# A change to a kernel

A Trainium2 kernel in raw Bass. Each change is traced through the code before it is run; then its result is given, and at the end why.

## The inputs

From the reference program:

~~~python
D_MODEL = 1024
BATCH = 1
SEQ = 512
DEPTH = 1
N_META = 16
BLOCK = 128
N_PAD = BLOCK - N_META
EPS = 1e-6
N_BRANCH = 4
SB_DIM = 64
SB_HEADS = D_MODEL // 128
SB_W = SB_HEADS * SB_DIM
RET_QK = 64
RET_V = 128
RET_HEADS = D_MODEL // 256
RET_QK_W = RET_HEADS * RET_QK
RET_V_W = RET_HEADS * RET_V
RW_DIM = 64
RW_HEADS = D_MODEL // 128
RW_W = RW_HEADS * RW_DIM
RW_W_LORA = 64
RW_A_LORA = 64
RW_V_LORA = 32
RW_G_LORA = 128
RW_IN = 3 * RW_W + RW_W_LORA + RW_A_LORA + RW_G_LORA
RW_LN_EPS = 64e-5
SW_DIM = 64
SW_QH = D_MODEL // 128
SW_KVH = SW_QH // 4
SW_G = SW_QH // SW_KVH
SW_Q_W = SW_QH * SW_DIM
SW_KV_W = SW_KVH * SW_DIM
WINDOW = 128
D_FF = 4 * D_MODEL
IN_SIZES = (SB_W, SB_W, SB_W,
            RET_QK_W, RET_QK_W, RET_V_W, RET_V_W,
            RW_IN,
            SW_Q_W, SW_KV_W, SW_KV_W,
            N_BRANCH * D_MODEL)
N_IN = 3 * SB_W + 2 * RET_QK_W + 2 * RET_V_W + RW_IN + SW_Q_W + 2 * SW_KV_W + N_BRANCH * D_MODEL
def setup_inputs(seed: int = 0) -> dict:
    key = jax.random.key(seed)
    keys = list(jax.random.split(key, 40))
    f32 = jnp.float32
    D = D_MODEL
    def nrm(shape, scale):
        return jax.random.normal(keys.pop(), shape, f32) * scale
    def gain(shape):
        return 1.0 + nrm(shape, 0.05)
    return {
        'x': nrm((BATCH, SEQ, D), 1.0),
        'meta': nrm((N_META, D), 1.0),
        'norm1_g': gain((DEPTH, D)),
        'w_in': nrm((DEPTH, D, N_IN), D ** -0.5),
        'rw_mu': jax.random.uniform(keys.pop(), (DEPTH, RW_IN), f32),
        'rw_w0': jax.random.uniform(keys.pop(), (DEPTH, RW_W), f32, -6.0, -1.0),
        'rw_w2': nrm((DEPTH, RW_W_LORA, RW_W), 0.5 * RW_W_LORA ** -0.5),
        'rw_a0': nrm((DEPTH, RW_W), 0.5),
        'rw_a2': nrm((DEPTH, RW_A_LORA, RW_W), 0.5 * RW_A_LORA ** -0.5),
        'rw_g2': nrm((DEPTH, RW_G_LORA, RW_W), RW_G_LORA ** -0.5),
        'rw_kk': 1.0 + nrm((DEPTH, RW_W), 0.1),
        'rw_ka': 1.0 + nrm((DEPTH, RW_W), 0.1),
        'rw_rk': nrm((DEPTH, RW_HEADS, RW_DIM), 0.1),
        'rw_ln_g': gain((DEPTH, RW_W)),
        'rw_ln_b': nrm((DEPTH, RW_W), 0.02),
        'rw_v0': nrm((DEPTH - 1, RW_W), 0.5),
        'rw_v1': nrm((DEPTH - 1, D, RW_V_LORA), D ** -0.5),
        'rw_v2': nrm((DEPTH - 1, RW_V_LORA, RW_W), 0.5 * RW_V_LORA ** -0.5),
        'sw_qn_g': gain((DEPTH, SW_DIM)),
        'sw_kn_g': gain((DEPTH, SW_DIM)),
        'sw_sink': nrm((DEPTH, SW_QH), 0.5),
        'p_sb': nrm((DEPTH, SB_W, D), SB_W ** -0.5),
        'p_ret': nrm((DEPTH, RET_V_W, D), RET_V_W ** -0.5),
        'p_rw': nrm((DEPTH, RW_W, D), RW_W ** -0.5),
        'p_sw': nrm((DEPTH, SW_Q_W, D), SW_Q_W ** -0.5),
        'w_o': nrm((DEPTH, D, D), D ** -0.5),
        'norm2_g': gain((DEPTH, D)),
        'w_up': nrm((DEPTH, D, D_FF), D ** -0.5),
        'w_down': nrm((DEPTH, D_FF, D), 0.5 * D_FF ** -0.5),
    }
def setup_inputs(seed=0):
    import zlib
    import numpy as np
    out = dict(_drawn_inputs(seed))
    spreads = {}
    factors = {'rw_w2': 8.0,
     'rw_kk': 2.827,
     'rw_ln_g': 4.39,
     'rw_ln_b': 8.0,
     'sw_qn_g': 8.0,
     'sw_kn_g': 8.0,
     'sw_sink': 8.0,
     'norm2_g': 2.855}
    for name, (base, spread) in spreads.items():
        noise = np.random.default_rng([zlib.crc32(name.encode()), seed]).standard_normal(out[name].shape)
        drawn = base * np.exp(spread * noise) if base else spread * noise
        out[name] = __import__('jax').numpy.asarray(drawn.astype(out[name].dtype))
    for name, factor in factors.items():
        out[name] = (out[name] * factor).astype(out[name].dtype)
    return out
~~~

## The kernel

This version passes the check below. Parts that the changes do not touch are left out, as marked.

~~~python
from contextlib import ExitStack
import numpy as np
import concourse.bass as bass
from concourse import mybir
ALU = mybir.AluOpType
ACT = mybir.ActivationFunctionType
AX = mybir.AxisListType
F32 = mybir.dt.float32
F32R = mybir.dt.float32r
P = 128
D = 1024
KD = D // P
T = 512
NB = T // P
N_META = 16
MB = 32
L = MB + T
# ... lines 18 to 23 left out
RWH = 8
RETH = 4
SWH = 8
CH = 64
NCHUNK = 1 + T // CH
LEVELS = 6
NEG = -1.0e30
# ... lines 31 to 38 stand in the diff
SB_E = 3
RET_FILL = [(2, 1)] * 5
RET_POST_FILL = [(0, 1), (1, 2), (1, 2), (2, 2)]
# ... lines 42 to 48 left out
def gate_jobs(br):
    return [("gate", br, i) for i in range(KD)]
# ... lines 51 to 54 left out
SPILLED = ("rgate", "bq", "bk", "bv", "bg", "dq", "dk", "bdv")
PHASE_A = [("bq", t, 0) for t in range(2)] + [("bk", t, 0) for t in range(2)] + \
          [("rgate", BRANCH_RW, i) for i in range(KD)] + \
          [("bv", 0, b) for b in range(NB + 1)] + [("bg", 0, 0)] + \
          [("bdv", 0, b) for b in range(NB + 1)] + \
          [("bg", t, 0) for t in range(1, 4)] + \
          [("dq", t, 0) for t in range(4)] + [("dk", 0, 0)] + \
          [("ak", t, 0) for t in range(4)] + [("aq", t, 0) for t in range(4)]
PHASE_B = av_jobs("av") + proj_jobs(BRANCH_RW) + gate_jobs(BRANCH_SB)
PHASE_D = proj_jobs(BRANCH_SB) + gate_jobs(BRANCH_RET)
PHASE_E = proj_jobs(BRANCH_RET) + gate_jobs(BRANCH_SW)
# ... lines 66 to 71 left out
JOBS = (PHASE_C + PHASE_A + PHASE_B + PHASE_D + PHASE_E + proj_jobs(BRANCH_SW) + PHASE_O + up_jobs(0) +
        down_jobs(0) + up_jobs(1) + down_jobs(1))
JOB_NO = {j: n for n, j in enumerate(JOBS)}
def units_of(job):
# ... lines 76 to 78 left out
    if kind in ("aq", "ak", "bq", "bk", "bg", "dq", "dk"):
        base = {"aq": AQ, "ak": AK, "bq": BQ, "bk": BK, "bg": BG, "dq": DQ, "dk": DK}[kind]
        return [("w_in", base + a)]
    if kind in ("av", "bv"):
        base = {"av": AV, "bv": BV}[kind]
        return [("w_in", base + 2 * a), ("w_in", base + 2 * a + 1)]
    if kind == "bdv":
        return [("w_in", BV + 2), ("w_in", BV + 3), ("w_in", DV)]
    if kind in ("gate", "rgate"):
# ... lines 88 to 96 left out
UNITS, UNIT_NO, LAST_JOB = [], {}, {}
for _n, _j in enumerate(JOBS):
    for _u in units_of(_j):
        if _u not in UNIT_NO:
# ... lines 101 to 111 left out
SPILL_NO = {n: i for i, n in enumerate(n for n, j in enumerate(JOBS) if j[0] in SPILLED)}
# ... lines 113 to 176 left out
def build(nc, x, meta, weights, lora, consts, params, gain, out):
    with ExitStack() as ctx:
# ... lines 179 to 239 left out
        C1 = place("rw_c1", [P, RWH, CH], at=at)
# ... lines 241 to 250 left out
        gate_t = place("gate_t", [P, KD, T], at=at)
# ... lines 252 to 283 left out
        rq = place("ret_q", [P, 2, T], at=at)
        rk = place("ret_k", [P, 2, L], at=at)
        rvm = place("ret_vm", [MB, T], at=at)
        assert at[0] <= top
        at = [region]
        rg = place("ret_g", [P, 4, T], at=at)
# ... lines 290 to 297 left out
        rv = place("ret_v", [P, NB, T], at=at)
# ... lines 299 to 308 left out
        dq = place("sw_q", [P, 4, T], at=at)
        dk = place("sw_k", [P, L], at=at)
        dv = place("sw_v", [P, NB, P], at=at)
# ... lines 312 to 326 left out
        pst = ctx.enter_context(nc.psum_tensor("pst", [P, 8, 512], F32))
        def scratch(name, shape):
            return nc.dram_tensor("wait_" + name, shape, F32).ap()
        spill = {"rgate": scratch("gate", (P, KD, T)), "bq": scratch("ret_q", (P, 2, T)),
# ... lines 331 to 354 left out
        tanh_done = sem("tanh_done")
# ... lines 356 to 362 left out
        c1_done = [sem("c1_done0"), sem("c1_done1")]
        c1_copied = [sem("c1_copied0"), sem("c1_copied1")]
# ... lines 365 to 375 left out
        yf_ready, yh_ready, yl_ready = sem("yf_ready"), sem("yh_ready"), sem("yl_ready")
        spill_copied = sem("spill_copied")
        spill_out = [sem("spill_out0"), sem("spill_out1")]
        gates_in, ret_qk_in, sw_in = sem("gates_in"), sem("ret_qk_in"), sem("sw_in")
        ret_g_in, ret_v_in = sem("ret_g_in"), sem("ret_v_in")
        out_done = sem("out_done")
        job_out = {k: sem(k + "_out") for k in
                   ("aq", "ak", "av", "gate", "proj", "wo", "up", "down")}
        gate_tanh = sem("gate_tanh")
# ... lines 385 to 387 left out
        z_done, z_ln, z_sp, z_spm, z_arg, z_a, z_am, o_done = (
            sem("z_done"), sem("z_ln"), sem("z_sp"), sem("z_spm"), sem("z_arg"),
            sem("z_a"), sem("z_am"), sem("o_done"))
# ... lines 391 to 393 left out
        rkt_done, rkd_ready, rs_done, rsc_ready, rkv_done, rstate, ro_done, ro_ready = (
            sem("rkt_done"), sem("rkd_ready"), sem("rs_done"), sem("rsc_ready"), sem("rkv_done"), sem("rstate"),
            sem("ro_done"), sem("ro_ready"))
# ... lines 397 to 463 left out
        br_order = [BRANCH_RW, BRANCH_SB, BRANCH_RET, BRANCH_SW]
        def y_count(br):
            return 4 * br_order.index(br)
# ... lines 467 to 473 left out
        def by_parity(b, g):
            h0, every = 4 * g, slice(0, rw_blocks[b][0])
            return [(every, every, slice(h0, h0 + 4, 2), 4 + 2 * g)] + \
                   [(to, at_, slice(h0 + 1, h0 + 4, 2), 5 + 2 * g) for to, at_ in turned(b)]
        def two(row):
            return row.rearrange("p (h d) -> p h d", h=2)
        def out_rows_of(b, h):
            return [at_ if h % 2 else to for to, at_ in turned(b)]
        rw_blocks = [(MB, 0)] + [(P, MB + P * b) for b in range(NB)]
        levels_of = [LEVELS - 1] + [LEVELS] * NB
        level0 = [sum(levels_of[:b]) for b in range(NB + 1)]
        block = ctx.enter_context(nc.Block())
        def run_after_rw(pieces, jobs, f):
            def g(name, *a):
                if name in f:
                    f[name](*a)
            g("reload_early")
            g("sb_prep")
            g("sb_keys")
            g("sb_z", 0)
            jobs(2)
            g("sb_soft", 0)
            jobs(NB - 2)
            g("sb_meta", 0)
            jobs(NB + 2)
            g("sb_values")
            for h in range(SBH):
                g("sb_mask", h)
                g("sb_sums", h)
                pieces(SB_FILL[h][0])
                g("sb_arg", h)
                if h + 1 < SBH:
                    g("sb_z", h + 1)
                    g("sb_soft", h + 1)
                g("sb_amask", h)
                pieces(SB_FILL[h][1])
                g("sb_o", h)
                if h % 4 == 3:
# ... lines 512 to 518 stand in the diff
            for b in range(NB + 1):
                g("ret_scores", b)
# ... lines 521 to 526 stand in the diff
                pieces(RET_FILL[b][1])
                g("sw_sum", b)
                g("sw_norm", b)
# ... lines 530 to 548 left out
            g("load_x2")
# ... lines 550 to 553 left out
            for b in range(NB):
# ... lines 555 to 557 left out
                g("norm2", b)
                if b:
                    g("norm2_turn", b - 1)
            g("up_early", 0)
            g("norm2_low", NB - 2)
            g("norm2_turn", NB - 1)
# ... lines 564 to 569 left out
        def _(sp):
            def token_block(b):
                sp.dma_start(xt[:, b, :], x[0, P * b:P * b + P, :]).then_inc(xb_in[b], 16)
            def weight_unit(u):
                sp.dma_start(raw[:, u % RAW_SLOTS, :], weights[u]).then_inc(raw_in[u % RAW_SLOTS], 16)
            token_block(0)
            sp.dma_start(cst[:, 0:P], consts[:, 0:P]).then_inc(turn_in, 16)
            sp.wait_ge(zeros_ready, 2)
            sp.dma_start(xm[MB - N_META:MB, :], meta).then_inc(x_in, 16)
# ... lines 579 to 582 left out
            sp.dma_start(par[:], params).then_inc(const_in, 16)
            for u in range(1, RAW_SLOTS):
                weight_unit(u)
            sp.dma_start(cst[:, P:NCONST], consts[:, P:NCONST]).then_inc(table_in, 16)
            sp.dma_start(lor[:], lora).then_inc(table_in, 16)
            def swap_halves(t):
                for to, at_ in ((slice(0, HD), slice(HD, P)), (slice(HD, P), slice(0, HD))):
                    sp.dma_start(sb_kx[t % 2][to, :].rearrange("p (a b) -> p a b", a=2),
# ... lines 591 to 596 stand in the diff
                if u == first_proj + 1:
                    sp.wait_ge(yl_ready, 4)
                    sp.wait_ge(*all_out("ak", ("ak", 3, 0)))
                    sp.wait_ge(*all_out("aq", ("aq", 3, 0)))
                    swap_halves(0)
                    swap_halves(1)
                if u in (first_proj + 5, first_proj + 7):
# ... lines 604 to 609 stand in the diff
                    sp.wait_ge(job_out["down"], 8 + 4 * c + b + 1)
                    sp.dma_start(out[0, P * b:P * b + P, T * c:T * c + T], x2[:, b, T * c:T * c + T])\
                        .then_inc(out_done, 16)
            sp.wait_ge(out_done, 16 * 2 * NB)
        @block.gpsimd
        def _(pool):
# ... lines 616 to 625 left out
            def sb_prep():
                pool.wait_ge(yl_ready, 4)
# ... lines 628 to 649 left out
            def sw_values():
                pool.wait_ge(yl_ready, 12)
                pool.wait_ge(zeros_ready, 4)
                nc.gpsimd.memset(dvmd[:], 0.0).then_inc(pool_step, 1)
                pool.wait_ge(pool_step, 2)
                for kv in range(2):
                    for j in range(4):
# ... lines 657 to 663 stand in the diff
                for _ in range(k):
                    n, part, parts = PIECES[piece[0]]
                    if part == parts - 1:
# ... lines 667 to 671 left out
            low(UNIT_NO[units_of(PHASE_C[-1])[0]] + W_SLOTS)
# ... lines 673 to 675 left out
            def level_mask(b, l):
                n, m = rw_blocks[b][0], chunks_of(b)[0][2]
                step = level0[b] + l
# ... lines 679 to 687 left out
            for b in range(NB + 1):
                fill = RW_FILL[b]
                level_mask(b, 0)
                level_mask(b, 1)
                pieces(fill["tok"] + fill["score"])
                for l in range(levels_of[b]):
                    if 1 <= l < levels_of[b] - 1:
                        level_mask(b, l + 1)
                    pieces(fill["c1"][l] + fill["tu"][l])
                pieces(fill["f"] + fill["wz"] + fill["mn"] + fill["end"])
# ... lines 698 to 703 left out
        def _(act):
# ... lines 705 to 724 left out
            def token_scale(b):
# ... lines 726 to 729 left out
                A(rs0[0:r, b:b + 1], rs0[0:r, b:b + 1], ACT.Exp, scale=-0.5).then_inc(rs_ready, 1)
# ... lines 731 to 756 left out
            def rw_prep(t):
# ... lines 758 to 762 left out
                A(halves(tt["LAM"][:]), pst[:, 4:6, 0:HL], ACT.Tanh, scale=0.5, bias=half_wa[:, t:t + 1])\
                    .then_inc(lora_act, 1)
                act.wait_ge(lora_done, 2 * t + 2)
                A(halves(tt["AA"][:]), pst[:, 6:8, 0:HL], ACT.Tanh, scale=0.5, bias=half_wa[:, 4 + t:5 + t])\
# ... lines 767 to 773 left out
                A(tt["E3"][:], tt["LG"][:], ACT.Exp, scale=-1.0).then_inc(e_ready, 1)
# ... lines 775 to 777 left out
                link(A(tt["RN"][:], tt["RN"][:], ACT.Ln, scale=2.0 ** 20))
                A(tt["RN"][:], tt["RN"][:], ACT.Exp, scale=-0.5, bias=float(10 * np.log(2.0))).then_inc(rn_ready, 1)
# ... lines 780 to 791 left out
            def spill_job(n):
                kind, a, b = JOBS[n]
                i, s = SPILL_NO[n], job_slot(n)
                one, buf = pst[:, 2 * s, :], stage[:, i % 2, :]
                if i >= 2:
                    act.wait_ge(spill_out[i % 2], 16 * (i // 2))
                func, scale, rows, to = ACT.Copy, 1.0, P, spill[kind]
                if kind == "bk" or kind == "dk":
                    src, n_ = pair(s), L
                    buf_in = halves(buf)
                    dst = to[:, a, :] if kind == "bk" else to
                else:
                    n_ = T
                    if kind == "rgate":
                        func, scale, dst = ACT.Tanh, 0.5, to[:, b, :]
                    elif kind in ("bv", "bdv"):
                        n_ = 2 * P if kind == "bv" else 3 * P
                        if b:
                            dst = to[:, b - 1, :]
                        else:
                            rows, dst = MB, spill[kind + "m"]
                    else:
                        dst = to[:, a, :]
                    src, buf_in = one[0:rows, 0:n_], buf[0:rows, 0:n_]
                A(buf_in, src, func, scale=scale).then_inc(spill_copied, 1)
                after_job(n)
                act.wait_ge(spill_copied, i + 1)
                act.dma_start(dst, buf[0:rows, 0:n_]).then_inc(spill_out[i % 2], 16)
            def reload_early():
                act.wait_ge(yl_ready, 4)
# ... lines 822 to 838 stand in the diff
                one, two = pst[:, 2 * s, :], pair(s)
                if kind in ("aq", "ak", "gate", "up") + SPILLED:
                    act.wait_ge(dense_done, n + 1)
# ... lines 842 to 844 left out
                if kind == "aq":
                    A(sb_q[:, a, :], one, ACT.Copy, scale=float(HD) ** -0.5).then_inc(job_out[kind], 1)
                elif kind == "ak":
                    A(halves(sb_k[:, a, :]), two, ACT.Copy).then_inc(job_out[kind], 1)
                elif kind == "gate":
# ... lines 850 to 856 stand in the diff
                        if not in_window[0]:
                            use_tables("natural_log_exp_and_others")
                elif kind == "up":
# ... lines 860 to 862 left out
                    A(ub[:, i % 2, :], one, ACT.Relu).then_inc(job_out[kind], 1)
                    act.wait_ge(job_out[kind], i + 1)
# ... lines 865 to 868 left out
            def sb_meta(grp):
                act.wait_ge(zm_done, grp + 1)
                link(A(sb_em[:], pst[:, 7, :], ACT.Abs))
                link(A(sb_em[:], sb_em[:], ACT.Exp, scale=-1.0))
# ... lines 873 to 875 left out
            def sb_prep():
                high(UNIT_NO[units_of(("av", 1, 0))[-1]] + 1)
                act.wait_ge(yl_ready, 4)
# ... lines 879 to 881 left out
            def sb_z(h):
# ... lines 883 to 887 left out
                A(e0, e0, ACT.Exp, scale=-1.0)
# ... lines 889 to 891 left out
                link(A(e1, e1, ACT.Exp, scale=-1.0))
                A(e1, e1, ACT.Ln, bias=1.0).then_inc(z_ln, 1)
            def sb_sums(h):
# ... lines 895 to 909 left out
            def sb_end(grp):
                for t in (2 * grp, 2 * grp + 1):
                    act.wait_ge(o_done, t + 1)
                    if t == 0:
                        assert PIECES[piece[0]][0] >= y_free(BRANCH_SB)
                        act.wait_ge(dense_done, y_free(BRANCH_SB))
# ... lines 916 to 921 stand in the diff
            def ret_out(b):
                if b:
                    act.wait_ge(ro_done, b)
# ... lines 925 to 931 left out
            def ret_norm(h):
                act.wait_ge(rss_done, h + 1)
                link(A(rsq[:, h % 2, :], pst[:, 4 + h % 2, :], ACT.Ln, scale=-1.0 / P, bias=EPS))
                A(rsq[:, h % 2, :], rsq[:, h % 2, :], ACT.Exp, scale=-0.5).then_inc(rrs_ready, 1)
                act.wait_ge(ry_ready, h + 1)
                if h == 0:
                    assert PIECES[piece[0]][0] >= y_free(BRANCH_RET)
                    act.wait_ge(dense_done, y_free(BRANCH_RET))
                A(y_hi[:, h, :], ro[:, h, :], ACT.Copy).then_inc(yh_ready, 1)
            def sw_square(i):
                n, src = (T, dq[:, i - 1, :]) if i else (L, dk[:])
                if i == 0:
                    act.wait_ge(sw_in, 48)
# ... lines 945 to 947 left out
            def sw_norm(i):
                sq = dsq[:, i % 2, 0:T if i else L]
                act.wait_ge(dss_done, i + 1)
                if i:
                    link(A(sq, pst[:, 3, :], ACT.Ln, scale=1.0 / HD, bias=EPS))
                else:
                    A(sq[:, 0:HL], pst[:, 1, 0:HL], ACT.Ln, scale=1.0 / HD, bias=EPS)
                    link(A(sq[:, HL:L], pst[:, 3, 0:HL], ACT.Ln, scale=1.0 / HD, bias=EPS))
                A(sq, sq, ACT.Exp, scale=-0.5).then_inc(drs_ready, 1)
            def sw_keys():
                act.wait_ge(dn_ready, 1)
                act.wait_ge(ro_done, NB)
                for kv in range(2):
                    own, other = slice(HD * kv, HD * kv + HD), slice(HD - HD * kv, P - HD * kv)
                    act.dma_start(dk2[other, kv, :], dk[own, :]).then_inc(dk2_in, 16)
            def sw_values():
                in_window[0] = True
                use_tables("exp_and_others")
                act.wait_ge(yl_ready, 12)
# ... lines 967 to 991 left out
            def load_x2():
                in_window[0] = False
                use_tables("natural_log_exp_and_others")
                act.wait_ge(yl_ready, y_count(BRANCH_SW) + 4)
                act.dma_start(x2[:], x[0].rearrange("(b p) d -> p b d", p=P)).then_inc(x2_in, 16)
            def merge_tile(k):
                if k == 0:
                    act.wait_ge(dense_done, JOB_NO[("gate", BRANCH_SW, KD - 1)] + 1)
                act.wait_ge(job_out["proj"], 3 * KD + k + 1)
                A(x_hi[:, k, :], merged[:, k, :], ACT.Copy, scale=0.5).then_inc(m_hi, 1)
            def norm2(b):
# ... lines 1003 to 1006 left out
                link(A(ss2[:, 1, b:b + 1], ss2[:, 0, b:b + 1], ACT.Ln, scale=1.0 / D, bias=EPS))
                A(ss2[:, 1, b:b + 1], ss2[:, 1, b:b + 1], ACT.Exp, scale=-0.5).then_inc(rs2_ready, 1)
            def norm2_turn(b):
                for k in range(KD):
                    if k % 4 == 0:
                        act.wait_ge(h2t_done, 2 * b + k // 4 + 1)
                    A(x_hi[:, k, P * b:P * b + P], norm2_psum(b, k), ACT.Copy, scale=PAR("norm2_g", k))\
# ... lines 1014 to 1017 left out
            A(WA[0:HD, :], WA[0:HD, :], ACT.Tanh).then_inc(tanh_done, 1)
            act.wait_ge(c_mixed, 2)
            A(SG[:], SG[:], ACT.Tanh, scale=0.5).then_inc(tanh_done, 1)
# ... lines 1021 to 1025 left out
            for b, (n, c0) in enumerate(rw_blocks):
                m = chunks_of(b)[0][2]
                act.wait_ge(tok_done, 4 * b + 1)
                A(FK[0:n, :, 0, :], pst[0:n, 4, :].rearrange("p (h d) -> p h d", h=RWH), ACT.Copy).then_inc(tok_act, 1)
                act.wait_ge(tok_done, 4 * b + 2)
                A(VT[0:n, :], pst[0:n, 5, :], ACT.Copy).then_inc(tok_act, 1)
# ... lines 1032 to 1042 stand in the diff
                    last = A(FK[to, hs, 1, :], two(pst[at_, bank, 0:128]), ACT.Copy)
                last.then_inc(f_copied[0], 1)
                act.wait_ge(wz_done, 2 * b + 2)
                for to, at_, hs, bank in by_parity(b, 1):
                    last = A(FK[to, hs, :, :], pst[at_, bank, 256:512].rearrange("p (h a d) -> p h a d", h=2, a=2),
                             ACT.Copy)
                last.then_inc(wz_ready[1], 1)
                pieces(fill["f"] + fill["wz"] + fill["mn"] + fill["end"])
# ... lines 1051 to 1065 left out
            for t in range(4):
                act.wait_ge(postv_done, t + 1)
                link(A(post["rs"][:], pst[:, 7 - 4 * (t % 2), :], ACT.Ln, scale=1.0 / HD, bias=RW_LN_EPS))
                A(post["rs"][:], post["rs"][:], ACT.Exp, scale=-0.5).then_inc(postr_ready, 1)
# ... lines 1070 to 1072 left out
                act.wait_ge(yf_ready, t + 1)
                A(y_hi[:, t, :], KR[:, t, 0, MB:L], ACT.Copy).then_inc(yh_ready, 1)
            run_after_rw(pieces, jobs, dict(
# ... lines 1076 to 1082 stand in the diff
            def link(ins):
                ins.then_inc(dve_step, 1)
                steps[0] += 1
# ... lines 1086 to 1167 left out
            def job(n):
# ... lines 1169 to 1173 left out
                if kind == "av":
                    cols = slice(2 * P * a, 2 * P * a + 2 * P)
                    if b == 0:
                        dve.wait_ge(yl_ready, 4)
                        V.tensor_copy(sb_vm[:, cols], pst[0:MB, 2 * s, 0:2 * P]).then_inc(job_out[kind], 1)
                    else:
                        V.tensor_copy(sb_v[:, b - 1, cols], pst[:, 2 * s, 0:2 * P]).then_inc(job_out[kind], 1)
                elif kind == "proj":
                    if a == br_order[0]:
                        dve.wait_ge(gates_in, 16)
                    else:
                        dve.wait_ge(gate_tanh, kind_no(n) // 4 - 1)
                    if a == br_order[0]:
                        V.scalar_tensor_tensor(out=merged[:, b, :], in0=gate_t[:, b, :], scalar=1.0, in1=one,
                                               op0=ALU.add, op1=ALU.mult).then_inc(job_out[kind], 1)
                    else:
                        link(V.scalar_tensor_tensor(out=one, in0=gate_t[:, b, :], scalar=1.0, in1=one,
                                                    op0=ALU.add, op1=ALU.mult))
                        V.tensor_tensor(merged[:, b, :], one, merged[:, b, :], ALU.add).then_inc(job_out[kind], 1)
                elif kind == "wo":
                    dve.wait_ge(x2_in, 16)
                    dst = x2[:, b, 2 * P * a:2 * P * a + 2 * P]
                    V.tensor_tensor(dst, pst[:, 2 * s, 0:2 * P], dst, ALU.add).then_inc(job_out[kind], 1)
                elif kind == "up":
                    i = kind_no(n)
                    r, q = ub[:, i % 2, :], usq[:, i % 2, :]
                    dve.wait_ge(job_out[kind], i + 1)
# ... lines 1201 to 1203 left out
                elif kind == "down":
                    c, kk = b
                    if kk == FH // 2 - 1:
                        dve.wait_ge(dense_done, n + 1)
                        for blk in range(NB):
                            dst = x2[:, blk, T * c:T * c + T]
                            V.tensor_tensor(dst, pst[:, down_bank(c, blk), :], dst, ALU.add)\
                                .then_inc(job_out["down"], 1)
            def sb_keys():
# ... lines 1213 to 1218 left out
            def sb_meta(grp):
# ... lines 1220 to 1222 left out
            def sb_soft(h):
# ... lines 1224 to 1230 left out
            def sb_sums(h):
# ... lines 1232 to 1246 left out
            def sb_end(grp):
                for t in (2 * grp, 2 * grp + 1):
                    dve.wait_ge(yh_ready, y_count(BRANCH_SB) + t + 1)
                    V.tensor_tensor(y_lo[:, t, :], pst[:, 1 + 2 * (t % 2), :], y_hi[:, t, :].bitcast(F32),
                                    ALU.subtract).then_inc(yl_ready, 1)
            def ret_gate():
                dve.wait_ge(ret_qk_in, 64)
                for t in range(2):
                    V.tensor_tensor(rqd[:, t, :].rearrange("p (b i) -> p b i", b=NB),
# ... lines 1256 to 1261 stand in the diff
                n = P if b else MB
                dve.wait_ge(rkt_done, b + 1)
                V.tensor_tensor(rkd[0:n], pst[0:n, 4, 0:2 * P].rearrange("p (h d) -> p h d", h=RETH),
# ... lines 1265 to 1285 left out
            def ret_norm(h):
# ... lines 1287 to 1289 left out
                V.scalar_tensor_tensor(out=y, in0=y, scalar=0.5, in1=rg[:, h, :], op0=ALU.mult, op1=ALU.mult)\
                    .then_inc(ry_ready, 1)
                dve.wait_ge(yh_ready, y_count(BRANCH_RET) + h + 1)
                V.tensor_tensor(y_lo[:, h, :], y, y_hi[:, h, :].bitcast(F32), ALU.subtract).then_inc(yl_ready, 1)
            def sw_norm(i):
                dve.wait_ge(drs_ready, i + 1)
                y = dq[:, i - 1, :] if i else dk[:]
# ... lines 1297 to 1299 left out
            def sw_keys():
                dve.wait_ge(dn_ready, 1)
                dve.wait_ge(ro_done, NB)
                for kv in range(2):
                    own = slice(HD * kv, HD * kv + HD)
                    V.tensor_copy(dk2[own, kv, :], dk[own, :]).then_inc(keys_copied, 1)
# ... lines 1306 to 1343 left out
            def sw_out(i):
# ... lines 1345 to 1348 left out
                dve.wait_ge(yh_ready, y_count(BRANCH_SW) + i - YSW_STEPS + (1 if i == YSW_STEPS else 2))
                V.tensor_tensor(y_lo[:, ts, cols], pst[:, 6, P:3 * P].rearrange("p (t q) -> p t q", t=2),
                                y_hi[:, ts, cols].bitcast(F32), ALU.subtract)\
                    .then_inc(*((ysw_ready, 1) if i < 2 * NB - 1 else (yl_ready, 4)))
                if i == YSW_STEPS:
                    dve.wait_ge(yh_ready, y_count(BRANCH_SW) + 2)
# ... lines 1355 to 1360 left out
            def norm2(b):
# ... lines 1362 to 1371 left out
            for b, (n, c0) in enumerate(rw_blocks):
# ... lines 1373 to 1377 left out
                for g in range(2):
                    for par_ in range(2):
                        dve.wait_ge(am_done, 4 * b + 2 * g + par_ + 1)
                        V.tensor_tensor(
                            AM[0:n, 4 * g + par_:4 * g + 4:2, :, 0:m],
                            pst[0:n, 4 + 2 * g + par_, :].rearrange("p (h q c) -> p h q c", h=2, q=4)[:, :, :, 0:m],
                            four(C("rw_mask", rows=n))[:, :, 0:m].unsqueeze(1).broadcast_to([n, 2, 4, m]),
# ... lines 1385 to 1390 stand in the diff
                        last_level = l == levels_of[b] - 1
                        added = x_ready[g] if last_level else x_added[g]
                        if l == 0:
                            dve.wait_ge(m_ready[g], step + 1)
                            V.tensor_tensor(XX[0:n, hs, 0:m], MM[0:n, step % 2, hs, 0:m], idb, ALU.add)\
                                .then_inc(added, 1)
                        else:
                            dve.wait_ge(u_done[g], step - b)
                            for to, at_, hp, bank in by_parity(b, g):
                                last = V.tensor_tensor(XX[to, hp, 0:m], XX[to, hp, 0:m],
                                                       two(pst[at_, bank, 256:384])[:, :, 0:m], ALU.add)
# ... lines 1402 to 1406 left out
                        V.transpose(TT[0:n, hs, 0:m], XX[0:n, hs, 0:m]).then_inc(x_ready[g], 1)
                dve.wait_ge(f_done, 2 * b + 2)
                for to, at_, hs, bank in by_parity(b, 1):
                    last = V.tensor_copy(FK[to, hs, 1, :], two(pst[at_, bank, 0:128]))
                last.then_inc(f_copied[1], 1)
                dve.wait_ge(wz_done, 2 * b + 1)
                for to, at_, hs, bank in by_parity(b, 0):
                    last = V.tensor_copy(FK[to, hs, :, :],
                                         pst[at_, bank, 256:512].rearrange("p (h a d) -> p h a d", h=2, a=2))
                last.then_inc(wz_ready[0], 1)
                for g in range(2):
                    ts = slice(2 * g, 2 * g + 2)
                    for ci, (_, col, _) in enumerate(chunks_of(b)):
                        c = 2 * b - 1 + ci if b else 0
                        bank = 4 + 2 * g + ci
                        dve.wait_ge(mn_done, 2 + 4 * (b - 1) + 2 * g + ci + 1 if b else g + 1)
                        gcb = GC[:, ts, c:c + 1].broadcast_to([P, 2, HD])
                        nps = pst[:, bank, 256:384].rearrange("p (h d) -> p h d", h=2)
# ... lines 1425 to 1428 left out
                        V.tensor_tensor(rr, rr, pst[:, bank, 0:128].rearrange("p (h d) -> p h d", h=2), ALU.add)
                        V.tensor_tensor(MD[:, ci, ts, :], pst[:, bank, 128:256].rearrange("p (h d) -> p h d", h=2),
# ... lines 1431 to 1451 left out
            for t in range(4):
# ... lines 1453 to 1463 left out
                dve.wait_ge(yh_ready, t + 1)
                if t == 0:
                    for i in range(2):
# ... lines 1467 to 1473 stand in the diff
        @block.tensor
        def _(pe):
            M = nc.tensor.matmul
# ... lines 1477 to 1487 left out
            def job_begin(n, emptied_before=True):
# ... lines 1489 to 1491 left out
                pe.wait_ge(lo_ready, UNIT_NO[units_of(JOBS[n])[-1]] + 1)
                return s
            def feature_job(job, cols, part=0, parts=1):
                n = JOB_NO[job]
                s = job_begin(n) if part == 0 else job_slot(n)
                u = UNIT_NO[units_of(job)[0]]
                for i, (c0, c1) in enumerate(cols):
# ... lines 1499 to 1502 left out
                    for k in ks:
                        if n == 0:
                            pe.wait_ge(hlo_ready, 4 + 4 * i + k // 4)
                        last = product3(pst[:, 2 * s + i, 0:c1 - c0],
                                        [((wslice(w_hi, u, k), wslice(w_lo, u, k)),
                                          (h_hi[:, k, c0:c1], h_lo[:, k, c0:c1]))], k == 0, k == KD - 1)
# ... lines 1509 to 1571 left out
            def job(n, part, parts):
# ... lines 1573 to 1590 left out
                elif kind == "proj":
                    s = job_begin(n)
                    pe.wait_ge(yl_ready, y_count(a) + 4)
# ... lines 1594 to 1609 left out
                elif kind == "up":
                    if a == 1 and b < 2:
                        pe.wait_ge(job_out["down"], 4)
# ... lines 1613 to 1623 left out
                elif kind == "down":
                    c, kk = b
                    pe.wait_ge(u_lo_ready, FH * a + 2 * kk + 2)
                    if kk == 0 and a == 1:
                        pe.wait_ge(job_out["down"], 8)
                    pe.wait_ge(lo_ready, u + 1)
                    us = u % W_SLOTS
                    for j in range(2):
                        f = 2 * kk + j
                        ws = slice(T * j, T * j + T)
                        for blk in range(NB):
                            if c == 0 and f == 0 and blk >= 2:
                                pe.wait_ge(job_out["up"], FH * (a + 1) + blk - NB + 1)
# ... lines 1637 to 1644 left out
            def sb_meta(grp):
# ... lines 1646 to 1652 left out
            SB_AT = [(4, 0), (5, 0), (6, 0), (5, 3 * P)]
            def sb_z(h):
# ... lines 1655 to 1658 left out
                for kb in range(NB):
                    if h and kb < 2:
                        pe.wait_ge(z_a, 2 * h - 1 + kb)
                    bank, c = SB_AT[kb]
# ... lines 1663 to 1671 left out
            def sb_arg(h):
# ... lines 1673 to 1675 left out
                def add(kb, first, mask, values):
                    bank, c = SB_AT[kb]
                    return M(pst[:, bank, c + first:c + SBW[kb]], mask, values, start=False, stop=True,
# ... lines 1679 to 1713 left out
            def sb_o(h):
# ... lines 1715 to 1718 left out
                if h % 4 == 1 and grp:
                    pe.wait_ge(yl_ready, y_count(BRANCH_SB) + 2 * grp)
                if h == 1:
                    pe.wait_ge(*all_out("av", ("av", 1, NB)))
                bank = 1 + 2 * (t % 2)
                for kb in range(NB):
                    for hh in (h - 1, h):
                        last = M(pst[sb_rows(hh), bank, P * kb:T], sb_v[:, kb, HD * hh:HD * hh + HD],
# ... lines 1727 to 1729 left out
            def sb_end(grp):
                pe.wait_ge(sb_vmd_ready, 16 * SBH)
                pe.wait_ge(zm_a, grp + 1)
                for h in range(4 * grp, 4 * grp + 4):
                    last = M(pst[sb_rows(h), 1 + 2 * (h // 2 % 2), :], sb_vmd[:, h, :], sb_em[:], start=False, stop=True)
                    if h % 2:
                        last.then_inc(o_done, 1)
            def ret_scores(b):
                n, c0 = rw_blocks[b]
# ... lines 1739 to 1745 stand in the diff
                    last = nc.tensor.transpose(pst[0:n, 4, P * t:P * t + P], rk[:, t, toks], ident)
                last.then_inc(rkt_done, 1)
                if b:
                    if b > 1:
                        pe.wait_ge(rsc_ready, 2 * (b - 1))
                    for h in range(RETH):
                        r = slice(HD * (h % 2), HD * (h % 2) + HD)
                        last = M(pst[:, 5 + h % 2, P * (h // 2):P * (h // 2) + P], rk[r, h // 2, toks],
                                 rq[r, h // 2, P * (b - 1):P * b], start=True, stop=True)
                    last.then_inc(rs_done, 1)
            def ret_out(b):
# ... lines 1757 to 1763 stand in the diff
                        last = M(pst[HD * (h % 2):HD * (h % 2) + HD, 4, 2 * P + P * (h // 2):3 * P + P * (h // 2)],
                                 rkd[0:n, h, :], vv[:, P * h:P * h + P], start=True, stop=True)
                    last.then_inc(rkv_done, 1)
                if b:
# ... lines 1768 to 1773 stand in the diff
                        o = pst[:, 7 if b % 2 else 1, P * h:P * h + P]
                        M(o, rv[:, b - 1, P * h:P * h + P], rsc[:, h, :], start=True, stop=False)
                        last = M(o, rsz[:, h, :], rqd[:, h // 2, P * (b - 1):P * b], start=False, stop=True)
# ... lines 1777 to 1790 left out
            def sw_scores(i):
# ... lines 1792 to 1800 left out
                for j in range(4):
# ... lines 1802 to 1804 left out
                    M(pst[:, 4 + j % 2, o:o + w], dq[r, h // 2, P * b:P * b + P],
# ... lines 1806 to 1808 left out
                for j in range(4):
                    h = 4 * kv + j
                    r = slice(HD * (h % 2), HD * (h % 2) + HD)
                    last = M(pst[:, 6 + j % 2, MB * (j // 2):MB * (j // 2) + MB], dq[r, h // 2, P * b:P * b + P],
# ... lines 1813 to 1829 left out
            def sw_out(i):
# ... lines 1831 to 1833 left out
                if i == 0:
                    pe.wait_ge(sw_in, 48)
# ... lines 1836 to 1858 left out
            def norm2_turn(b):
# ... lines 1860 to 1873 left out
            for b, (n, c0) in enumerate(rw_blocks):
# ... lines 1875 to 1905 left out
                for l in range(levels_of[b]):
                    step = level0[b] + l
                    for g in range(2 if l else 0):
# ... lines 1909 to 1914 left out
                        last.then_inc(c1_done[g], 1)
                    pieces(fill["c1"][l])
                    for g in range(2 if l else 0):
                        pe.wait_ge(c1_copied[g], step - b)
# ... lines 1919 to 1924 left out
                for g in range(2):
                    pe.wait_ge(x_ready[g], level0[b] + levels_of[b])
# ... lines 1927 to 2013 left out
            run_after_rw(pieces, jobs, dict(
                sb_meta=sb_meta, sb_z=sb_z, sb_arg=sb_arg, sb_o=sb_o, sb_end=sb_end, ret_scores=ret_scores,
# ... lines 2016 to 2044 left out
~~~

## The check

Each version is built for the chip and then run in the instruction-level simulator with its race detector on. The run must end, and the outputs must be finite and agree with the reference within bounds. A version can fail by a data race, a semaphore race, a deadlock, NaN or inf, wrong values, a read of memory that it has not written, or a refusal by the build. The simulator fills memory that was never written with NaN and refuses most reads of bytes that still belong to an earlier tile. The race detector takes semaphore waits and drains, with what follows from them, as order. Queue order serves between TensorE's matmuls and transposes, except in the row-tile case below; on another engine it does not order a compute instruction's write after an earlier compute instruction's read, whatever the distance. It also counts as data races, when nothing orders them, two engines on one PSUM bank and 32-partition quadrant, reads included; two matmuls from different row tiles of one tiling mode into one bank and quadrant; and two Pool instructions in which different Q7 cores both read or both write the same 16 partitions, the cores being counted from each operand's start partition. A wait on an engine's compute instruction covers its earlier compute instructions. Most reads of SBUF or PSUM bytes last written under another tensor's name are refused, padding included.

## Change 1, to the kernel above

~~~diff
--- before.py
+++ after.py
@@ -31,8 +31,8 @@
 AQ, AK, AV, BQ, BK, BV, BG, CIN, DQ, DK, DV, GZ = 0, 4, 8, 12, 14, 16, 20, 24, 38, 42, 43, 44
 CR, CK, CV, CWA, CG = 0, 4, 8, 12, 13
 BRANCH_SB, BRANCH_RET, BRANCH_RW, BRANCH_SW = 0, 1, 2, 3
-RW_FILL = [dict(tok=1, score=1, c1=[2, 1, 1, 1, 1], tu=[0, 1, 1, 2, 2], f=1, wz=1, mn=1, end=2)] + \
-          [dict(tok=1, score=1, c1=[2, 1, 1, 1, 1, 1], tu=[0, 2, 2, 2, 2, 2], f=1, wz=1, mn=1, end=3)] * NB
+RW_FILL = [dict(tok=1, score=0, c1=[3, 1, 1, 1, 1], tu=[0, 1, 1, 2, 2], f=1, wz=1, mn=1, end=2)] + \
+          [dict(tok=1, score=0, c1=[3, 1, 1, 1, 1, 1], tu=[0, 2, 2, 2, 2, 2], f=1, wz=1, mn=1, end=3)] * NB
 RW_PREP_FILL = [4, 8]
 RW_NORM_FILL = [2, 2, 2, 4]
 SB_FILL = [(2, 0)] * 7 + [(2, 2)]
@@ -512,7 +512,6 @@
                     g("sb_end", h // 4)
                 if h == 3:
                     g("sb_meta", 1)
-            g("reload_late")
             g("ret_prep")
             pieces(2)
             g("ret_gate")
@@ -521,6 +520,8 @@
                 pieces(RET_FILL[b][0])
                 g("ret_out", b)
                 g("sw_square", b)
+                if b == 0:
+                    g("ret_gate_low")
                 if b == NB:
                     g("ret_square", 0)
                     g("ret_square", 1)
@@ -591,6 +592,19 @@
                                  sb_k[at_, t, MB:].rearrange("p (a b) -> p a b", a=2)[:, :, P:2 * P])\
                         .then_inc(swap_in[t % 2], 16)
                     sp.dma_start(sb_qx[to, t % 2, :], sb_q[at_, t, P:T]).then_inc(swap_in[t % 2], 16)
+            def reload_late():
+                sp.wait_ge(o_done, 4)
+                for i in range(2):
+                    sp.wait_ge(spill_out[i], 16 * ((len(SPILL_NO) + 1 - i) // 2))
+                sp.dma_start(rk[:], spill["bk"]).then_inc(ret_qk_in, 16)
+                sp.dma_start(rq[:], spill["bq"]).then_inc(ret_qk_in, 16)
+                sp.dma_start(rvm[:, 0:2 * P], spill["bvm"]).then_inc(ret_qk_in, 16)
+                sp.dma_start(rvm[:, 2 * P:], spill["bdvm"][:, 0:2 * P]).then_inc(ret_qk_in, 16)
+                sp.dma_start(rv[:, :, 0:2 * P], spill["bv"]).then_inc(ret_v_in, 16)
+                sp.dma_start(rv[:, :, 2 * P:], spill["bdv"][:, :, 0:2 * P]).then_inc(ret_v_in, 16)
+                sp.dma_start(rg[:], spill["bg"]).then_inc(ret_g_in, 16)
+                for tile, kept in ((dk, spill["dk"]), (dq, spill["dq"]), (dv, spill["bdv"][:, :, 2 * P:])):
+                    sp.dma_start(tile[:], kept).then_inc(sw_in, 16)
             first_proj = UNIT_NO[("p", BRANCH_RW, 0)]
             for u in range(RAW_SLOTS, NU):
                 sp.wait_ge(lo_ready, u - RAW_SLOTS + 1)
@@ -604,6 +618,8 @@
                     t = (u - first_proj - 1) // 2
                     sp.wait_ge(z_done, 2 * (2 * t - 2))
                     swap_halves(t)
+                if u == UNIT_NO[("p", BRANCH_SB, 1)]:
+                    reload_late()
                 weight_unit(u)
             for c in range(2):
                 for b in range(NB):
@@ -657,7 +673,7 @@
                         pool.dma_start(dvmd[MB * j:MB * j + MB, kv, j, :], spill["bdvm"][:, 2 * P + HD * kv:2 * P + HD * kv + HD])\
                             .then_inc(sw_vmd_ready, 16)
             def ret_prep():
-                pool.wait_ge(yl_ready, 8)
+                pool.wait_ge(o_done, 4)
                 nc.gpsimd.memset(rsz[:], 0.0).then_inc(zeros_ready, 1)
             piece = [FIRST_PIECE[len(PHASE_C)]]
             def pieces(k):
@@ -822,17 +838,6 @@
                 for i in range(2):
                     act.wait_ge(spill_out[i], 16 * ((len(SPILL_NO) + 1 - i) // 2))
                 act.dma_start(gate_t[:], spill["rgate"]).then_inc(gates_in, 16)
-            def reload_late():
-                act.wait_ge(yl_ready, 8)
-                act.dma_start(rk[:], spill["bk"]).then_inc(ret_qk_in, 16)
-                act.dma_start(rq[:], spill["bq"]).then_inc(ret_qk_in, 16)
-                act.dma_start(rvm[:, 0:2 * P], spill["bvm"]).then_inc(ret_qk_in, 16)
-                act.dma_start(rvm[:, 2 * P:], spill["bdvm"][:, 0:2 * P]).then_inc(ret_qk_in, 16)
-                act.dma_start(rg[:], spill["bg"]).then_inc(ret_g_in, 16)
-                act.dma_start(rv[:, :, 0:2 * P], spill["bv"]).then_inc(ret_v_in, 16)
-                act.dma_start(rv[:, :, 2 * P:], spill["bdv"][:, :, 0:2 * P]).then_inc(ret_v_in, 16)
-                for tile, kept in ((dq, spill["dq"]), (dk, spill["dk"]), (dv, spill["bdv"][:, :, 2 * P:])):
-                    act.dma_start(tile[:], kept).then_inc(sw_in, 16)
             def job(n):
                 kind, a, b = JOBS[n]
                 s = job_slot(n)
@@ -850,7 +855,7 @@
                     i = kind_no(n)
                     act.wait_ge(job_out["proj"], i + 1)
                     A(gate_t[:, b, :], one, ACT.Copy).then_inc(job_out[kind], 1)
-                    if b % 4 == 3:
+                    if b % 4 == 3 and (a, b) != (BRANCH_SB, 3):
                         use_tables("exp_and_others")
                         act.wait_ge(job_out[kind], i + 1)
                         A(gate_t[:, b - 3:b + 1], gate_t[:, b - 3:b + 1], ACT.Tanh, scale=0.5).then_inc(gate_tanh, 1)
@@ -916,6 +921,8 @@
                     A(y_hi[:, t, :], pst[:, 1 + 2 * (t % 2), :], ACT.Copy).then_inc(yh_ready, 1)
             def ret_gate():
                 use_tables("exp_and_others")
+                act.wait_ge(job_out["gate"], 4)
+                A(gate_t[:, 0:4], gate_t[:, 0:4], ACT.Tanh, scale=0.5).then_inc(gate_tanh, 1)
                 act.wait_ge(ret_g_in, 16)
                 A(rth[:], rg[:], ACT.Tanh, scale=0.5).then_inc(tanh_done, 1)
                 use_tables("natural_log_exp_and_others")
@@ -1032,11 +1039,11 @@
                 fill = RW_FILL[b]
                 pieces(fill["tok"] + fill["score"])
                 for l in range(levels_of[b]):
-                    for g in range(2 if l else 0):
-                        act.wait_ge(c1_done[g], level0[b] - b + l)
-                        for to, at_, hs, bank in by_parity(b, g):
+                    if l:
+                        act.wait_ge(c1_done[0], level0[b] - b + l)
+                        for to, at_, hs, bank in by_parity(b, 0):
                             last = A(C1[to, hs, 0:m], two(pst[at_, bank, 0:128])[:, :, 0:m], ACT.Copy)
-                        last.then_inc(c1_copied[g], 1)
+                        last.then_inc(c1_copied[0], 1)
                     pieces(fill["c1"][l] + fill["tu"][l])
                 act.wait_ge(f_done, 2 * b + 1)
                 for to, at_, hs, bank in by_parity(b, 0):
@@ -1076,7 +1083,7 @@
                 sb_meta=sb_meta, sb_z=sb_z, sb_prep=sb_prep, sb_sums=sb_sums, sb_arg=sb_arg, sb_end=sb_end, ret_gate=ret_gate, ret_out=ret_out,
                 ret_square=ret_square, ret_norm=ret_norm, sw_square=sw_square, sw_norm=sw_norm, sw_keys=sw_keys, sw_values=sw_values,
                 sw_probs=sw_probs, sw_turn=sw_turn, sw_out=sw_out, merge_tile=merge_tile,
-                norm2=norm2, norm2_turn=norm2_turn, load_x2=load_x2, reload_early=reload_early, reload_late=reload_late))
+                norm2=norm2, norm2_turn=norm2_turn, load_x2=load_x2, reload_early=reload_early))
         @block.vector
         def _(dve):
             steps = [0]
@@ -1256,6 +1263,7 @@
                                     rq[:, t, :].rearrange("p (b i) -> p b i", b=NB),
                                     C("ret_qdec", P * t, P * t + P).unsqueeze(1).broadcast_to([P, NB, P]),
                                     ALU.mult).then_inc(rqd_ready, 1)
+            def ret_gate_low():
                 dve.wait_ge(tanh_done, 3)
                 V.scalar_tensor_tensor(out=rg[:], in0=rth[:], scalar=1.0, in1=rg[:], op0=ALU.add, op1=ALU.mult)
             def ret_scores(b):
@@ -1385,6 +1393,11 @@
                             ALU.mult).then_inc(am_ready, 1)
                 idb = C("ident_chunk", 0, m, n).unsqueeze(1).broadcast_to([n, 4, m])
                 for l in range(levels_of[b]):
+                    if l:
+                        dve.wait_ge(c1_done[1], level0[b] - b + l)
+                        for to, at_, hp, bank in by_parity(b, 1):
+                            last = V.tensor_copy(C1[to, hp, 0:m], two(pst[at_, bank, 0:128])[:, :, 0:m])
+                        last.then_inc(c1_copied[1], 1)
                     for g in range(2):
                         hs = slice(4 * g, 4 * g + 4)
                         step = level0[b] + l
@@ -1467,7 +1480,7 @@
                         dve.wait_ge(spill_out[i], 16 * ((len(SPILL_NO) + 1 - i) // 2))
                 V.tensor_tensor(y_lo[:, t, :], y, y_hi[:, t, :].bitcast(F32), ALU.subtract).then_inc(yl_ready, 1)
             run_after_rw(pieces, jobs, dict(
-                sb_keys=sb_keys, sb_meta=sb_meta, sb_soft=sb_soft, sb_sums=sb_sums, sb_end=sb_end, ret_gate=ret_gate,
+                sb_keys=sb_keys, sb_meta=sb_meta, sb_soft=sb_soft, sb_sums=sb_sums, sb_end=sb_end, ret_gate=ret_gate, ret_gate_low=ret_gate_low,
                 ret_scores=ret_scores, ret_out=ret_out, ret_norm=ret_norm, sw_norm=sw_norm, sw_keys=sw_keys,
                 sw_scores=sw_scores, sw_probs=sw_probs, sw_turn=sw_turn, sw_out=sw_out,
                 merge_tile=merge_tile, norm2=norm2, norm2_low=norm2_low))
@@ -1739,7 +1752,6 @@
                 toks = slice(c0, c0 + n)
                 if b == 0:
                     pe.wait_ge(ret_qk_in, 64)
-                    pe.wait_ge(yl_ready, y_count(BRANCH_RET))
                 else:
                     pe.wait_ge(rstate, 4 * b)
                 for t in range(2):
@@ -1757,7 +1769,7 @@
                 n, c0 = rw_blocks[b]
                 if b < NB:
                     pe.wait_ge(rkd_ready, b + 1)
-                    if b == 0:
+                    if b == 1:
                         pe.wait_ge(ret_v_in, 32)
                     vv = rv[:, b - 1, :] if b else rvm[:]
                     for h in range(RETH):
@@ -1768,6 +1780,8 @@
                     pe.wait_ge(rsc_ready, 2 * b)
                     if b == 1:
                         pe.wait_ge(rqd_ready, 2)
+                    if b == 2:
+                        pe.wait_ge(yl_ready, y_count(BRANCH_RET))
                     if b >= 3:
                         pe.wait_ge(ro_ready, b - 2)
                     for h in range(RETH):
~~~

### Trace

1. Hunks in order.
- RW_FILL: one piece moves from `score` to `c1[0]`.
- `g("reload_late")` goes; `ret_gate_low` is called after `sw_square(0)`.
- SP gains `reload_late`, called at unit ("p", BRANCH_SB, 1). It waits `o_done` and `spill_out`, then issues ten DMAs.
- Pool `ret_prep`: `yl_ready, 8` becomes `o_done, 4`.
- ACT loses `reload_late`; gate SB job b=3 loses its Tanh, which moves to `ret_gate`.
- The C1 copy for g=1 moves from ACT to DVE (banks 6 and 7, `c1_done[1]`, `c1_copied[1]`).
- DVE: the `rg` multiply splits off into `ret_gate_low`.
- PE: `ret_scores(0)` drops `yl_ready`; `ret_out` waits `ret_v_in` at b=1 and `yl_ready` at b=2.

2. RW_FILL. Block 0 before: 1+1+(2+1+1+1+1); after: 1+0+(3+1+1+1+1). Both start 8. Blocks 1..4 likewise: 1+1+7 against 1+0+8. Pool, ACT and PE consume `fill[...]` from this dict in the same piece order, so piece numbers at block ends are unchanged. The printed loops let Pool, ACT and PE each call `pieces` with the new counts, zero included. This closes.

3. C1 on DVE, counts. ACT waited `c1_done[g], level0[b] - b + l`; DVE waits the same value. For b=0, l=1: 1. For b=1, l=1: level0=5, so 5-1+1=5 (block 0 gave 4, levels 1..4). For b=4, l=5: level0=5+18=23, so 24. PE waits `c1_copied[g], step - b`, the same numbers. ACT keeps g=0, DVE takes g=1, and each semaphore has one incrementer.

4. C1 order. Could DVE overwrite C1 heads 4..7 while PE still reads them for the previous level? `c1_done[1]` at level l is on a PE matmul issued after level l-1's reads of C1, and a wait covers earlier instructions of that engine. PE's next read waits `c1_copied[1]`, on the last of DVE's copies. Could DVE deadlock, since it waits for c1 before its own level-l work? Its level l-1 work, `added` for both groups, is already issued, and level l's X update waits `u_done`, which follows c1. PE's waits before c1 are left out, but c1 precedes `u_done` at the same level, and DVE's printed X update at that level needs `u_done`, so c1 cannot need that update. No cycle is printed.

5. C1 banks and legality. `by_parity(b, 1)` gives banks 6 and 7; ACT's g=0 gives 4 and 5. ACT and DVE therefore read different banks, and the PSUM page of the Trainium skill ties collisions to bank and quadrant. The copy from `at_` partitions to `to` partitions has the same form as DVE's existing `V.tensor_copy(FK[to, hs, 1, :], two(pst[at_, bank, 0:128]))`. PSUM is the only tensor input and the output is SBUF: legal.

6. Gate Tanh. Could `gate_tanh` count 1 come from tiles 4..7 instead of 0..3? SB proj b=0 is kind_no 8 and waits 8//4-1=1. If gate job b=7 ran before `ret_gate`, that wait would accept the wrong half. Pieces: heads 0..3 use 8, and the assert in `sb_end` at t=0 requires RW proj's reads to be past by then, which fits 8 proj jobs of one piece. Then heads 4..6 use 6, head 7 uses 2+2 and `pieces(2)` gives 2: 12 before `ret_gate`.

7. One piece per gate would finish the gates after 8 of those 12 and put SB proj in the last two pieces of head 7. There PE waits `yl_ready, 8` before its own `sb_end(1)`, and the passing kernel would hang. So gates take more than one piece. With two each, 12 pieces reach gate 5, and gate 7 ends at piece 16, inside RET_FILL. The order is then Tanh 0..3 (count 1), Tanh 4..7 (count 2), then proj. The table PIECES is left out, but this is the reading consistent with the passing code.

8. The Tanh's input: `act.wait_ge(job_out["gate"], 4)` follows gate 3, which head 7 reaches, so ACT does not wait on a later job of its own. The table is already `exp_and_others`. DVE reads after `gate_tanh`; RET gates overwrite only after `job_out["proj"], i + 1`. This closes.

9. SP reload, progress. With four RW proj units and eight gate units, the trigger is about first_proj+13. SP blocks there until `o_done` is 4, and needs unit +13 not be wanted earlier. PE needs gate units only to about +8 before `sb_end(1)`. Pool and ACT convert ahead by W_SLOTS, which is left out. After gate 3 (unit +7) the look-ahead must stay below +13 or Pool would block before `sb_amask(7)`. The existing swap trigger at first_proj+1 holds SP for `yl_ready, 4` in a similar way, six units after aq 3. That makes a modest look-ahead likely, though not proved. The prior SP wait on `lo_ready` likely needs a unit that twelve pieces release.

10. SP reload, memory. `o_done` is 2 after `sb_end(0)` and 4 after `sb_end(1)`, whose matmuls follow every SB matmul. PE's waits on SB operands, such as `sb_vmd_ready` and `zm_a`, make earlier SB work precede this. What remains is the `y_hi` and `y_lo` copy out of banks 1 and 3, which touches no SB tile shown. The DRAM sources are covered by both `spill_out` waits at their full counts. Semaphore totals stay: `ret_qk_in` 64, `ret_v_in` 32, `ret_g_in` 16, `sw_in` 48. The DMA page of the Trainium skill requires the full increment, and all waits use it. `ret_prep` has the same cover.

11. Dropped `yl_ready` at `ret_scores(0)`. ACT and DVE may still be reading banks 1 and 3. `ret_scores(0)` writes only bank 4, whose SB users ended before `o_done`. `sw_norm(0)` reads banks 1 and 3, so `sw_sum(0)` on PE writes them at b=0, before the new b=2 wait. Is that a race with DVE's `y_lo` subtract? `ret_out(0)` waits `rkd_ready, 1`, a DVE instruction after DVE's `sb_end(1)`, and `y_lo` itself waited `yh_ready`. Both readers are covered before `sw_sum(0)`. At b=1 the output is bank 7; at b=2 it is bank 1, with `yl_ready` 8 as well.

12. `ret_v_in` at b=1. `ret_out(0)` uses `rvm`, covered by `ret_qk_in, 64`; `rv[:, 0]` is first read at b=1, after the wait, in both matmul groups. This closes.

13. `ret_gate_low`. It waits `tanh_done, 3`: two RW Tanhs plus `rth`. That also orders ACT's read of `rg` before the in-place write. It comes before `ret_norm`, the reader of `rg`. The placement of `rth` is left out; ACT's b=1 output needs `rsc_ready` from DVE, issued after this multiply, so an overlap with `ro` would also be ordered.

14. Weighing. No fault is established. The riskiest new access is `sw_sum(0)` into banks 1 and 3 without the old `yl_ready` wait, closed by `pe.wait_ge(rkd_ready, b + 1)`. The leftover risk is SP's block at the trigger against the unseen W_SLOTS, a hang if the look-ahead is large. The forecast is a pass.

Verdict before the run: it passes the check (chance of passing: 80 in 100).

### Result

The version passed the check. It also gave the right result on a Trainium2 chip.

## Why change 1 passed

A near version failed with a data race:

~~~text
RaceCondition: Single-core race (core 0)
READ(ret_th_138) without proper synchronization with prior op WRITE(ret_o_137) which is Activation instruction #461, but this READ is only synchronized with Activation instructions through #456.
Prior Instruction I-2081 : ACT Activation wait:S[ro_done]>=1 out=[dt.float32@ret_o_137_set:[[2048, 128], [512, 4], [1, 128]]] in=[dt.float32@pst_set+3584:[[4096, 128], [1, 512]], 0, 1, 0] func=ActivationFunctionType.Copy  update:S[ro_ready]++1
[cut]
~~~

From that version to this one:

~~~diff
--- before.py
+++ after.py
@@ -521,5 +521,5 @@
                 g("ret_out", b)
                 g("sw_square", b)
-                if b == 1:
+                if b == 0:
                     g("ret_gate_low")
                 if b == NB:
~~~

The place that could most easily break is the split of `ret_gate`. `ret_gate_low` reads `rth` on DVE, and the message shows that the tile under `rth` (`ret_th_138`) shares bytes with the tile that ACT's `ret_out` copies into (`ret_o_137`).

In this version `ret_gate_low` runs at `b == 0`. On ACT, `ret_out(b)` does nothing for b=0 (`if b:`), and at b=1 it waits `ro_done`, 1. PE's output matmuls for b=1 wait `rsc_ready, 2 * b`, that is 2, which DVE supplies in its work for b=1, placed after the multiply. A wait on an engine's compute instruction covers its earlier compute instructions, so the read of `rth` is finished before ACT writes `ro`.

In the near version the call stood at `if b == 1:`, after `g("ret_out", b)`. DVE's `rsc_ready` for b=1 then preceded the multiply, so ACT's copy after `wait:S[ro_done]>=1` could land before DVE read `rth`. The message names that pair: the WRITE of `ret_o_137` is Activation #461, and the READ of `ret_th_138` is synchronized only through #456. `dve.wait_ge(tanh_done, 3)` orders the read after the Tanh alone. The rule is the checker's, that semaphore waits make order; the overlap comes from the message.

The trace in hindsight. The forecast was right. Step 13 decided it: it says `rth` might share bytes with `ro` and closes that by `rsc_ready`, "issued after this multiply"; the message confirms the overlap.

Recounted: C1 waits 1, 5 and 24; RW_FILL 8 for block 0 and 9 for later blocks, each unchanged; `gate_tanh` 8//4-1=1.

Steps 6 and 7 rest on PIECES, left out, and on an inference from the passing kernel. Step 9 rests on W_SLOTS, left out. Steps 4, 10 and 11 lean on left-out PE lines, among them the body of `sw_sum`. Step 13 leans on the left-out DVE lines that raise `rsc_ready`; their place in the work for b=1 is read from PE's printed waits. The pass settles step 9's doubt about SP blocking and supports the gate order that steps 6 and 7 infer, though not the exact count of pieces per gate; the chip run gave the right result too.

To carry over. When an instruction is moved later in a shared schedule, check whether another engine reuses the bytes it reads, and whether the semaphore that releases that write is still incremented after the moved read.
